# A change to a kernel

A Trainium2 kernel in Tile. Each change is traced through the code before it is run; then its result is given, and at the end why.

## The inputs

From the reference program:

~~~python
D_MODEL = 1024
BATCH = 1
SEQ = 256
DEPTH = 2
CHUNK = 64
HG_HEADS = 4
HG_DK = 128
HG_W = HG_HEADS * HG_DK
RET_HEADS = 4
RET_DK = 128
RET_DV = 256
RET_QK = RET_HEADS * RET_DK
RET_V = RET_HEADS * RET_DV
ML_HEADS = 4
ML_DK = 128
ML_DV = 256
ML_QK = ML_HEADS * ML_DK
ML_V = ML_HEADS * ML_DV
CONV_W = 4
D_FF = 4 * D_MODEL
EPS = 1e-6
GATE_CAP = 15.0
ROPE_BASE = 10000.0
N_EVEN = (DEPTH + 1) // 2
N_ODD = DEPTH // 2
EVEN_IN = 4 * HG_W + 2 * RET_QK + 2 * RET_V
EVEN_OUT = HG_W + RET_V
ODD_IN = 2 * ML_QK + 2 * ML_V + 2 * ML_HEADS
DEPTH_2 = 1
N_HEADS = 8
HEAD_DIM = 128
ATTN_WIDTH = N_HEADS * HEAD_DIM
CONV_WIDTH = 1024
CONV_K = 3
MOBA_BLOCK = 256
MOBA_TOPK = 3
Q_CHUNK = 8
N_BUCKETS = 32
MAX_DISTANCE = 128
IN_WIDTHS = (ATTN_WIDTH, ATTN_WIDTH, ATTN_WIDTH, ATTN_WIDTH,
             CONV_WIDTH, CONV_WIDTH, CONV_WIDTH, CONV_WIDTH,
             D_MODEL, D_MODEL)
IN_COLS = sum(IN_WIDTHS)
IN_OFFSETS = tuple(int(o) for o in np.cumsum(IN_WIDTHS)[:-1])
def setup_inputs(seed=0):
    out = dict(first_inputs(seed))
    for name, value in second_inputs(seed + 1).items():
        if name != "x":
            out[name + "_2"] = value
    return out
def setup_inputs(seed=0):
    import zlib
    import numpy as np
    out = dict(_drawn_inputs(seed))
    spreads = {}
    factors = {'hg_lower_bound': 2.934,
     'od_conv_b': 7.458,
     'norm_g_2': 8.0,
     'rel_bias_2': 64.0,
     'w_o_attn_2': 3.774}
    for name, (base, spread) in spreads.items():
        noise = np.random.default_rng([zlib.crc32(name.encode()), seed]).standard_normal(out[name].shape)
        drawn = base * np.exp(spread * noise) if base else spread * noise
        out[name] = __import__('jax').numpy.asarray(drawn.astype(out[name].dtype))
    for name, factor in factors.items():
        out[name] = (out[name] * factor).astype(out[name].dtype)
    return out
~~~

## The kernel

This version passes the check below. Parts that the changes do not touch are left out, as marked.

~~~python
import math
from contextlib import ExitStack
import numpy as np
import concourse.bass as bass
import concourse.tile as tile
from concourse import mybir
from concourse._compat import with_exitstack
F32 = mybir.dt.float32
F32R = mybir.dt.float32r
U32 = mybir.dt.uint32
AF = mybir.ActivationFunctionType
ALU = mybir.AluOpType
AX = mybir.AxisListType
D = 1024
S = 256
EPS = 1e-6
NEG = -1.0e30
# ... lines 18 to 24 stand in the diff
    def __init__(self, gen):
        self.gen = gen
        self.wake = 0.0
# ... lines 28 to 34 stand in the diff
        self.R = {}
        self.jobs = []
        self.cur = None
        self.fin = 0.0
        self.pump = lambda: None
# ... lines 40 to 45 left out
    def t(self, v):
        self.E["p"] = v
    @staticmethod
    def span(ap):
        step = ap.ap[0][0]
        lo = ap.offset % step if step else ap.offset
        n = 1
        for s, k in ap.ap[1:]:
            n += s * (k - 1)
# ... lines 55 to 61 stand in the diff
            return self.FROM_PE
        return self.OTHER
    def op(self, e, cost, writes=(), reads=()):
        st = self.E[e]
        if e != "p":
            st = max(st, self.t - 3000.0)
        for ap in reads:
            nm, lo, hi = self.span(ap)
            for l, h, t, w in self.W.get(nm, ()):
                if l < hi and lo < h:
                    st = max(st, t + self.lat(w, e))
        for ap in writes:
            nm, lo, hi = self.span(ap)
            for tab in (self.W, self.R):
                for l, h, t, w in tab.get(nm, ()):
                    if l < hi and lo < h:
                        st = max(st, t + self.lat(w, e))
        f = st + cost
        for ap in writes:
            nm, lo, hi = self.span(ap)
            self.W[nm] = [r for r in self.W.get(nm, ()) if not (lo <= r[0] and r[1] <= hi)] + [(lo, hi, f, e)]
            self.R[nm] = [r for r in self.R.get(nm, ()) if not (lo <= r[0] and r[1] <= hi)]
        for ap in reads:
            nm, lo, hi = self.span(ap)
            self.R[nm] = [r for r in self.R.get(nm, ()) if r[3] != e or not (lo <= r[0] and r[1] <= hi)] \
                + [(lo, hi, f, e)]
        self.E[e] = f
# ... lines 89 to 99 left out
    def came(self, ap, t):
        nm, lo, hi = self.span(ap)
        self.W[nm] = self.W.get(nm, []) + [(lo, hi, t, "d")]
    def start(self, gen):
        j = Job(gen)
        self.jobs.append(j)
        if self.cur is None:
            self.step(j)
        return j
    def step(self, j):
        self.cur = j
        self.fin = self.t
        try:
            d = next(j.gen)
            j.emitted = d == LAST
            j.wake = max(self.fin + MARGIN, self.t + (d or 0.0))
        except StopIteration:
            j.emitted = j.done = True
            self.jobs.remove(j)
        self.cur = None
    def run(self):
# ... lines 121 to 131 stand in the diff
        if lay == "tk":
            self.p = [t.rearrange("p (t k c) -> p t k c", t=2, k=k) for t in (hi, lo)]
        else:
            self.p = [t.rearrange("p (k c) -> p k c", k=k) for t in (hi, lo)]
    def l(self, i, T, kt):
        if self.lay == "tk":
            return self.p[i][:, T, kt, :]
        return self.p[i][:, kt, T * 128:(T + 1) * 128]
    def r(self, i, kt):
        if self.lay == "tk":
            return self.p[i][:, :, kt, :]
        return self.p[i][:, kt, :]
# ... lines 144 to 148 left out
    def r(self, i, kt):
        return self.a[kt // 4].r(i, kt % 4)
@with_exitstack
def tile_model(ctx: ExitStack, tc: tile.TileContext, I: dict, out: bass.AP, stop=None):
    nc = tc.nc
    sc = Sched()
    cpool = ctx.enter_context(tc.tile_pool(name="const", bufs=1))
# ... lines 156 to 165 left out
    def s4(dt=F32, n=1024):
        return pool.tile([128, n], dt, tag="s4", bufs=10, name=nm("s4_"))
    def s2(dt=F32, n=512):
        return pool.tile([128, n], dt, tag="s2", bufs=8, name=nm("s2_"))
    def small(n=8):
        return pool.tile([128, 16], F32, tag="sm", bufs=24, name=nm("sm_"))
    def mmb():
        t = psum.tile([128, 512], F32, tag="mm", bufs=4, name=nm("mm_"))
        sc.reuse("mm", 4, t)
        return t
    def axb():
        t = psum.tile([128, 512], F32, tag="ax", bufs=4, name=nm("ax_"))
        sc.reuse("ax", 4, t)
        return t
# ... lines 180 to 186 left out
    def A(o, i, f=AF.Copy, **kw):
        c = fs(i) / 1.2 + 90
        ptr = [kw[k] for k in ("bias", "scale") if isap(kw.get(k))]
        acc = [kw["accum_out"]] if isap(kw.get("accum_out")) else []
        c += 93 * len(ptr) + 93 * len(acc)
        if f in TABLES and TABLES[f] != sc.table:
            sc.table = TABLES[f]
            c += 1283
        sc.op("a", c, [o] + acc, [i] + ptr)
        nc.scalar.activation(o, i, f, **kw)
    def tt(o, a, b, op, e="v"):
        sc.op(e, fs(o) * (1.0417 if e == "v" else 2.1) + 70, [o], [a, b])
        (nc.vector if e == "v" else nc.gpsimd).tensor_tensor(out=o, in0=a, in1=b, op=op)
    def ts(o, a, s1, s2_, op0, op1=None, e="v"):
        ptr = [k for k in (s1, s2_) if isap(k)]
        sc.op(e, fs(o) * (0.55 if e == "v" else 1.1) + 70 + 40 * len(ptr), [o], [a] + ptr)
        kw = {} if op1 is None else {"op1": op1}
        (nc.vector if e == "v" else nc.gpsimd).tensor_scalar(
            out=o, in0=a, scalar1=s1, scalar2=s2_, op0=op0, **kw)
    def stt(o, a, s, b, op0, op1, **kw):
        sc.op("v", fs(o) * 1.0417 + 70 + (60 if isap(s) else 0), [o], [a, b] + ([s] if isap(s) else []))
        nc.vector.scalar_tensor_tensor(out=o, in0=a, scalar=s, in1=b, op0=op0, op1=op1, **kw)
    def rec(o, i):
        sc.op("v", fs(i) * 6.3 + 60, [o], [i])
        nc.vector.reciprocal(o, i)
# ... lines 212 to 217 left out
    def mm(o, l, r, start, stop_, c):
        sc.op("p", c, [o], [l, r])
        nc.tensor.matmul(o, l, r, start=start, stop=stop_)
    def tr(o, i, idt, c=107.0):
        sc.op("p", c, [o], [i, idt])
        nc.tensor.transpose(o, i, idt)
    def raw(ap, off, dims):
# ... lines 225 to 233 stand in the diff
    ones = cpool.tile([128, 128], F32R, name="ones")
    vec_in = pool.tile([84, 128], F32, tag="s2", bufs=8, name="vec_in")
    vec = cpool.tile([128, 84], F32, name="vec")
    lbv = cpool.tile([128, 8], F32, name="lbv")
    silc = cpool.tile([128, 8], F32, name="silc")
    ghg = cpool.tile([128, 128], F32, name="ghg")
    gret = cpool.tile([128, 256], F32, name="gret")
    gml = cpool.tile([128, 256], F32, name="gml")
# ... lines 242 to 256 stand in the diff
    def unit(ap):
        units.append(ap)
        return len(units) - 1
    def U(uid, fn):
# ... lines 261 to 272 stand in the diff
        if len(src.shape) == 3:
            load(t.rearrange("p (a c) -> p a c", a=src.shape[1]), src)
        else:
            load(t, src)
        raws[k] = t
        free = st["done"][k - RB] if k >= RB else 0.0
        st["dma"] = max(st["dma"], free + 2000.0) + 1480.0
        st["arrive"].append(st["dma"])
        sc.W[t.tensor.name] = [(0, 1024, st["dma"], "d")]
        st["load"] += 1
    def emit_split():
        k = st["split"]
        kind, val = order[k]
        t = raws.pop(k)
# ... lines 287 to 298 stand in the diff
            k = st["split"]
            if st["load"] < len(order) and st["load"] < k + RB:
                emit_load()
                continue
            if k >= len(order):
# ... lines 304 to 310 stand in the diff
    def need(uid):
        while uid not in tiles:
            if st["load"] <= st["split"]:
                emit_load()
            emit_split()
    def run_prog():
        last = {}
        for i, s_ in enumerate(prog):
            if s_[0] == "u":
                last[s_[1]] = i
        for i, (k, uid, fn) in enumerate(prog):
            if k == "f":
# ... lines 323 to 343 stand in the diff
    def units2(w, k0, nk):
        return [unit(w[(k0 + j) * 128:(k0 + j + 1) * 128, 0:1024]) for j in range(nk)]
    def blockA(w, c0, act, evac, alloc=None):
        us = units1(w, c0)
        ps = {}
        def fn(j):
            def g(u):
                for T in range(2):
                    if j == 0:
                        ps[T] = (alloc or mmb)()
                    for a in range(2):
                        mmA(ps[T], act(), T, 2 * j + a, u, a * 512, j == 0 and a == 0, j == 3 and a == 1)
            return g
        for j in range(4):
            U(us[j], fn(j))
        F(lambda: evac(ps))
    def blockA_half(w, c0, act, evac):
        us = units1(w, c0)
        for T in range(2):
            ps = {}
            def fn(j, T=T, ps=ps):
                def g(u):
                    if j == 0:
                        ps[0] = mmb()
                    for a in range(2):
                        mmA(ps[0], act(), T, 2 * j + a, u, a * 512, j == 0 and a == 0, j == 3 and a == 1)
                return g
            for j in range(4):
                U(us[j], fn(j))
            F(lambda T=T, ps=ps: evac(T, ps[0]))
    def stagA(wcs, act, evac, before=None):
        us = [units1(w, c) for w, c in wcs]
        for T in range(2):
# ... lines 377 to 390 left out
    def blockB(w, c0, act, evac, alloc=None, nk=8):
        us = units1(w, c0, 0, nk)
        ps = []
# ... lines 394 to 404 left out
        F(lambda: evac(ps))
    def junk():
        return pool.tile([128, 512], F32, tag="junk", bufs=1, name=nm("junk_"))
    class Stat:
        def __init__(self):
# ... lines 410 to 416 stand in the diff
            rec(self.ss[:, 4:5], self.ss[:, 3:4])
            return self.ss[:, 4:5]
    def new_act8():
        return Act(a8(F32R), a8(F32R), "tk", 8)
    def to_act(src, act, T, k0, n):
        pt = axb()
        for j in range(n):
            tr(pt[:, j * 128:(j + 1) * 128], src[:, j * 128:(j + 1) * 128], ident)
        p3 = pt[:, :n * 128].rearrange("p (k c) -> p k c", k=n)
        A(act.w(0, T, k0, n), p3)
        tt(act.w(1, T, k0, n), p3, act.w(0, T, k0, n).bitcast(F32), ALU.subtract)
    def pre(T, g, act, shift=None):
        s_ = Stat()
        s_.first(x[:, T, 0:512])
        rs = s_.second(x[:, T, 512:1024])
        for h in range(2):
            c = slice(h * 512, h * 512 + 512)
            hb = s2()
            stt(hb, x[:, T, c], rs, g[:, c], ALU.mult, ALU.mult)
            if shift is not None:
                tt(hb, hb, shift[:, c], ALU.add)
            yield
            to_act(hb, act, T, h * 4, 4)
        yield LAST
    def post(T, st_, yb, g):
        rs = st_.second(yb[1])
        for h in range(2):
# ... lines 444 to 450 stand in the diff
        if gpre is not None:
            yield from pre(T, gpre() , act(), shift() if shift else None)
    class Stage:
        def __init__(self):
            self.job = {}
            self.act = None
        def get(self):
            if self.act is None:
                self.act = new_act8()
            return self.act
        def before(self, T):
# ... lines 462 to 465 left out
    def out_stag(us, act_of, nxt, gpost, gpre, shift=None, ybanks=None, first=True):
        n = len(us)
        yb = ybanks if ybanks is not None else {}
        for T in range(2):
            st_ = []
            for h, j in row_order(n):
                def g(u, T=T, h=h, j=j):
                    if first and j == 0:
                        yb[T, h] = mmb()
                    act, kt = act_of(j)
                    mmA(yb[T, h], act, T, kt, u, h * 512, first and j == 0, j == n - 1)
                U(us[j], g)
                if (h, j) == (0, n - 1):
# ... lines 479 to 481 left out
                    F(f0)
            def f1(T=T, st_=st_):
                nxt.job[T] = sc.start(chain(T, st_[0], (yb[T, 0], yb[T, 1]), gpost(),
                                            gpre, nxt.get, shift))
            F(f1)
    w_ev = I["ev_w_in"][0]
    h0 = Stage()
# ... lines 489 to 507 stand in the diff
        tr(pt[:, 0:84], vec_in, ident[0:84, 0:84])
        A(vec, pt[:, 0:84])
        e = small(16)
        m = small()
        tt(m[:, 0:4], vec[:, 0:4], vec[:, 4:8], ALU.max)
        tt(m[:, 0:4], m[:, 0:4], vec[:, 8:12], ALU.max)
        tt(e[:, 0:12].rearrange("p (a b) -> p a b", a=3), vec[:, 0:12].rearrange("p (a b) -> p a b", a=3),
           bc(m[:, 0:4], 3), ALU.subtract)
        A(e[:, 0:12], e[:, 0:12], AF.Exp)
        tt(m[:, 0:4], e[:, 0:4], e[:, 4:8], ALU.add)
        tt(m[:, 0:4], m[:, 0:4], e[:, 8:12], ALU.add)
        rec(m[:, 4:8], m[:, 0:4])
        tt(lbv[:, 0:4], e[:, 0:4], m[:, 4:8], ALU.mult)
        ts(lbv[:, 4:8], lbv[:, 0:4], -1.0, 1.0, ALU.mult, ALU.add)
        A(e[:, 0:8], vec[:, 76:84], AF.Sigmoid)
        tt(silc, vec[:, 76:84], e[:, 0:8], ALU.mult)
        yield LAST
# ... lines 525 to 530 stand in the diff
            E1["v", T] = v
        else:
            s_ = E1["vg", 1][:, T * 512:T * 512 + 512]
            A(s_, ps, AF.Sigmoid)
            tt(s_, ps, s_, ALU.mult)
            tt(s_.rearrange("p (h c) -> p h c", h=4), s_.rearrange("p (h c) -> p h c", h=4), bc(ghg, 4),
# ... lines 537 to 541 left out
    def ev_f(ps):
        def job():
            KQ, QP = a8(), a8()
            E1["KQ"], E1["QP"] = KQ, QP
            sf = s4()
            nc.gpsimd.memset(QP[:, 0:1024], 0.0)
            for i in range(2):
                A(sf[:, i * 512:i * 512 + 512], ps[i], AF.Sigmoid)
            for h in range(4):
                c = slice(h * 256, h * 256 + 256)
                ts(sf[:, c], sf[:, c], lbv[:, 4 + h:5 + h], lbv[:, h:h + 1], ALU.mult, ALU.add)
            ts(KQ[:, 0:1024], sf, -1.0, 1.0, ALU.mult, ALU.add)
            yield
            A(QP[:, 1024:2048], sf, AF.Ln)
            yield LAST
        E1["fjob"] = sc.start(job())
    blockB(w_ev, 512, h0.get, ev_f)
    def ev_q(ps):
        def job():
            s_ = s4()
            for i in range(2):
                A(s_[:, i * 512:i * 512 + 512], ps[i], AF.Sigmoid)
                tt(E1["KQ"][:, 1024 + i * 512:1536 + i * 512], ps[i], s_[:, i * 512:i * 512 + 512], ALU.mult)
            yield
            yield from hgrn()
        sc.finish(E1["fjob"])
        E1["hg"] = sc.start(job())
    def hgrn():
# ... lines 570 to 572 left out
        for T in range(2):
# ... lines 574 to 583 left out
        for T in range(2):
            masked(7, T, part(KQ, 0), part(KQ, 1024))
        yield
        for l in range(8):
            h = 1 << l
            gn = 512 // h
            E = s4()
# ... lines 591 to 612 left out
        for T in range(2):
            po = axb()
# ... lines 615 to 627 left out
            rec(s_[:, 8:12], s_[:, 4:8])
            tt(y3, po.rearrange("p (h c) -> p h c", h=4), s_[:, 8:12, None].to_broadcast([128, 4, 128]), ALU.mult)
            tt(y, y, E1["g", T], ALU.mult)
            yield
            to_act(y, act, T, 0, 4)
        yield LAST
    blockB(w_ev, 0, h0.get, ev_q)
    def ret_consts():
# ... lines 636 to 645 stand in the diff
            def job():
                dst = s4()
                E1[key] = dst
                for T in range(2):
                    p3 = ps[T].rearrange("p (h c) -> p h c", h=4)
                    m1, m2 = s2(), s2()
                    a3, b3 = (m.rearrange("p (h c) -> p h c", h=4) for m in (m1, m2))
                    cs, sn = (E1[k][:, T * 128:T * 128 + 128] for k in ("cos", "sin"))
# ... lines 654 to 667 left out
    def ret_scores():
        def job():
# ... lines 670 to 700 left out
    def ret_out(b):
        def job():
            S0, S1 = E1["S0"], E1["S1"]
            for T in range(2):
                po = axb()
# ... lines 706 to 727 left out
    def ret_g(b):
        def evac(ps):
            def job():
                sg = [s2(), s2()]
                for T in range(2):
                    A(sg[T], ps[T], AF.Sigmoid)
                for T in range(2):
                    tt(sg[T], ps[T], sg[T], ALU.mult)
                    tt(sg[T], sg[T], E1["o", T, b], ALU.mult)
                    yield
                    to_act(sg[T], E1["act_r"], T, 4 * b, 4)
                yield LAST
# ... lines 740 to 743 left out
            E1["rg", b] = sc.start(job())
        return evac
    def start_o0():
        sc.finish(E1["sjob"])
        E1["o0"] = sc.start(ret_out(0))
    F(start_o0)
    blockA(w_ev, 4096, h0.get, ret_g(0))
    blockA(w_ev, 4608, h0.get, ret_g(1))
# ... lines 752 to 758 stand in the diff
    us_h = units2(w_o, 0, 4)
    us_r = units2(w_o, 4, 8)
    yb0 = {}
    F(lambda: sc.finish(E1["hg"]))
    for T in range(2):
# ... lines 764 to 774 left out
    def mlp(l, stage, nxt, gpost, gpre, shift=None, ada=None):
        w1, w2 = I["mlp_w1"][l], I["mlp_w2"][l]
        Z = {}
# ... lines 778 to 781 left out
        def evac_a(T, b, ps):
            def job():
# ... lines 784 to 793 left out
                hi, lo = (Z[b].p[i][:, :, T * 128:T * 128 + 128] for i in range(2))
# ... lines 795 to 798 left out
        def evac_b(b):
            def evac(ps):
                def job():
                    Z[b] = z_tile(b)
                    for i in range(2):
                        r, s_ = s2(), s2()
                        A(r, ps[i], AF.Relu)
                        tt(s_, r, r, ALU.mult)
                        hi, lo = (Z[b].p[k][:, 2 * i:2 * i + 2, :].rearrange("p k c -> p (k c)") for k in range(2))
                        A(hi, r, AF.Square)
                        tt(lo, s_, hi.bitcast(F32), ALU.subtract)
                    yield LAST
# ... lines 811 to 824 left out
        stagA([(w1, 0), (w1, 512)], stage.get, evac_a, stage.before)
        for b in range(2, 8):
            blockB(w1, b * 512, stage.get, evac_b(b), axb)
            if b == 3:
                F(gains([k for k in (gpost, gpre) if k is not None]))
# ... lines 830 to 835 stand in the diff
    mlp(0, m0, o_in, ("g", 0, 3), ("g", 1, 0))
    marks["m0"] = (len(prog), o_in)
    w_od = I["od_w_in"][0]
    E2 = {}
    def od_v(T, b, ps):
        if b == 0:
            E2["v", T] = s4(n=1028)
            nc.gpsimd.memset(E2["v", T].rearrange("p (h c) -> p h c", h=4)[:, :, 256:257], 1.0)
        A(E2["v", T].rearrange("p (h c) -> p h c", h=4)[:, 2 * b:2 * b + 2, 0:256],
          ps.rearrange("p (h c) -> p h c", h=2))
    def od_gate_w():
        raw_w = s2()[:, 0:64]
        E2["gw"] = gw = pool.tile([128, 2, 8, 36], F32R, tag="gw", name="gw")
        nc.vector.memset(gw.bitcast(F32), 0.0)
        r3 = raw_w.rearrange("p (k c) -> p k c", k=8)
        load(r3, w_od[:, 3072:3080].rearrange("(k p) c -> p k c", p=128))
        for i in range(2):
# ... lines 853 to 858 stand in the diff
            ts(gb[32 * i:32 * i + 4, 1:2], gb[32 * i:32 * i + 4, 0:1], 1.0 / 15.0, None, ALU.mult)
    def od_gates():
        gw, gb = E2["gw"], E2["gb"]
        pg = axb()
        act = o_in.get()
        for kt in range(8):
            for i, (a, b) in enumerate(((0, 0), (1, 0), (0, 1))):
                mm(pg[0:36, 0:256], gw[:, a, kt, :], act.r(b, kt), kt == 0 and i == 0, kt == 7 and i == 2, 109.0)
        def job():
# ... lines 868 to 894 left out
            pc = axb()
            for T in range(2):
                for i, src in enumerate((a, B)):
                    tr(pc[:, T * 8 + i * 4:T * 8 + i * 4 + 4], src[:, T * 128:T * 128 + 128], ident[0:4, 0:4], 64.0)
            col = pool.tile([128, 16], F32, tag="col", name="col")
# ... lines 900 to 909 stand in the diff
                for k in range(2):
                    h = 2 * i + k
                    mm(pm[:, k * 256:k * 256 + 256], sel[:, h * 128:h * 128 + 128], ig, True, True, 432.0)
                W0 = s2()
                if i == 0:
                    E2["W1t"] = s2()
                W1 = E2["W1t"][:, i * 256:i * 256 + 256]
                for k in range(2):
                    h = 2 * i + k
                    stt(W0[:, k * 256:k * 256 + 256], pm[:, k * 256:k * 256 + 256], col[:, h:h + 1], mneg,
                        ALU.add, ALU.min)
                    stt(W1[:, k * 128:k * 128 + 128], pm[:, k * 256 + 128:k * 256 + 256], col[:, 8 + h:9 + h],
                        mneg[:, 0:128], ALU.add, ALU.min)
                A(W0, W0, AF.Exp)
                A(W1, W1, AF.Exp)
# ... lines 925 to 932 stand in the diff
            def job():
                y, s_ = s4(), s4()
                xs = s4()
                for i in range(2):
                    A(xs[:, i * 512:i * 512 + 512], ps[i])
                for c in range(4):
                    kc = o + c
                    p_ = ps[c // 2][:, (c % 2) * 256:(c % 2) * 256 + 256]
                    A(y[:, c * 256:c * 256 + 256], p_, AF.Identity, scale=vec[:, 12 + 24 + kc:13 + 24 + kc],
                      bias=vec[:, 44 + kc:45 + kc])
# ... lines 943 to 956 left out
    blockB(w_od, 0, o_in.get, od_qk("q", 0, 1.0))
    def od_k_evac(ps):
        od_qk("k", 4, 128.0 ** -0.5)(ps)
        E2["act"] = new_act8()
        def job():
            while not (E2["qjob"].done and E2["kjob"].done and E2["gjob"].done):
# ... lines 963 to 972 stand in the diff
                h = 2 * i + kk
                mm(sp[:, kk * 256:kk * 256 + 256], k[:, h * 256:h * 256 + 128], q[:, h * 256:h * 256 + 256],
                   True, True, 432.0)
            tt(E2["W0", i], sp, E2["W0", i], ALU.mult)
            sp = axb()
            for kk in range(2):
                h = 2 * i + kk
# ... lines 980 to 1036 stand in the diff
    def od_act(j):
        return E2["act"], j
    def od_out():
# ... lines 1040 to 1046 stand in the diff
                        yb[T, h] = mmb()
                    mmA(yb[T, h], E2["act"], T, j, u, h * 512, j == 0, j == 7)
                U(us_o[j], g)
                if (h, j) == (0, 7):
                    def f0(T=T, st_=st_):
                        st_.append(Stat())
                        st_[0].first(yb[T, 0])
                    F(f0)
            def f1(T=T, st_=st_):
                m1.job[T] = sc.start(chain(T, st_[0], (yb[T, 0], yb[T, 1]), G["g", 1, 1],
                                           lambda: G["g", 1, 2], m1.get))
            F(f1)
    od_out()
    marks["s8"] = (len(prog), m1)
    MOD = {}
    ada_units = [(k, c) for k in range(8) for c in range(3)]
    def ada_use(k, c):
# ... lines 1064 to 1069 stand in the diff
            else:
                stt(acc, t, silc[:, k:k + 1], acc, ALU.mult, ALU.add)
# ... lines 1072 to 1090 stand in the diff
            MOD[("shift", "scale", "gate")[c]] = dst
            yield
    y_in = Stage()
    marks["mlp1"] = (len(prog), None)
    mlp(1, m1, y_in, ("g", 1, 3), None, ada=lambda: MOD["scale"], shift=lambda: MOD["shift"])
    w_in = I["w_in_2"][0]
    E3 = {}
    stop3 = len(prog)
    marks["m1"] = (len(prog), y_in)
    def l3_v(T, b, ps):
# ... lines 1101 to 1115 stand in the diff
        scr = dram.tile([8, 128, 384], F32, name="scr")
        load(scr, bm[0:8, None, :].to_broadcast([8, 128, 384]))
        E3["bias"] = a8().rearrange("p (h c) -> p h c", h=8)
        load(E3["bias"], bass.AP(tensor=scr.tensor, offset=scr.offset + 127,
                                 ap=[[383, 128], [128 * 384, 8], [1, 256]]))
        yield LAST
    def silu_fm(ps, dst):
# ... lines 1123 to 1133 left out
    for b in range(2):
        blockB(w_in, 3072 + 512 * b, y_in.get, l3_g(b))
    def l3_q(b):
        def evac(ps):
            E3["q", b] = s4()
            for i in range(2):
                A(E3["q", b][:, i * 512:i * 512 + 512], ps[i], AF.Copy, scale=128.0 ** -0.5)
# ... lines 1141 to 1156 stand in the diff
        po = None
        for hh in range(4):
            h = 4 * b + hh
            o = hh * 256
            sp = axb()
            mm(sp[:, 0:128], q[:, o:o + 128], k[:, o:o + 128], True, True, 216.0)
            mm(sp[:, 128:384], q[:, o + 128:o + 256], k[:, o:o + 256], True, True, 432.0)
# ... lines 1164 to 1183 left out
            if hh % 2 == 0:
                po = axb()
# ... lines 1186 to 1188 left out
            if hh % 2 == 1:
                ob = s2()
                tt(ob, po, E3["g", b][:, (hh - 1) * 256:(hh + 1) * 256], ALU.mult)
                hi, lo = (E3["oT"].p[i][:, h - 1:h + 1, :].rearrange("p k c -> p (k c)") for i in range(2))
# ... lines 1193 to 1198 left out
    def conv_half(b):
# ... lines 1200 to 1204 left out
        def cx(ps):
            def job():
# ... lines 1207 to 1229 left out
        def cg(ps):
            def job():
                g = s4()
                t_ = a8(F32R)
                act = Act(t_[:, 0:1024], t_[:, 1024:2048], "kt", 4)
                E3["cT", b] = act
                silu_fm(ps, g)
                for i in range(2):
                    c = slice(i * 512, i * 512 + 512)
                    tt(g[:, c], g[:, c], K["y"][:, c], ALU.mult)
                    k0 = 2 * i
                    hi, lo = (act.p[n][:, k0:k0 + 2, :].rearrange("p k c -> p (k c)") for n in range(2))
                    A(hi, g[:, c])
                    tt(lo, g[:, c], hi.bitcast(F32), ALU.subtract)
                yield LAST
# ... lines 1245 to 1263 left out
    def wo_conv(b):
        def evac(ps):
            def job():
                if b == 0:
                    E3["mT"] = Act(a8(F32R), a8(F32R), "kt", 8)
                ma, mc = E3["ma", b], E3["mc", b]
                for i in range(2):
                    c = slice(i * 512, i * 512 + 512)
                    tt(mc[:, c], ps[i], mc[:, c], ALU.mult)
                    tt(ma[:, c], ma[:, c], mc[:, c], ALU.add)
                    k0 = 4 * b + 2 * i
                    hi, lo = (E3["mT"].p[n][:, k0:k0 + 2, :].rearrange("p k c -> p (k c)") for n in range(2))
                    A(hi, ma[:, c])
                    tt(lo, ma[:, c], hi.bitcast(F32), ALU.subtract)
                yield LAST
# ... lines 1279 to 1316 left out
    for T in range(2):
# ... lines 1318 to 1326 left out
        def ff(T=T):
# ... lines 1328 to 1339 left out
    for s_ in prog:
# ... lines 1341 to 1343 left out
    if "mlp1" in marks and stop in (None, "m1"):
        lo_, hi_ = marks["mlp1"][0], marks["m1"][0]
        us_m = [s_[1] for s_ in prog[lo_:hi_] if s_[0] == "u"]
        us_m = sorted(set(us_m), key=us_m.index)
        for n, kc in enumerate(ada_units):
            slots.setdefault(us_m[4 + 2 * n], []).append(kc)
        def mod_start():
            while any(k == "ada" for k, _ in order[st["split"]:]):
                if st["load"] <= st["split"]:
# ... lines 1353 to 1359 stand in the diff
        order.append(("w", uid))
        for k, c in slots.get(uid, []):
            order.append(("ada", (w_ada[k * 128:k * 128 + 128, c * 1024:c * 1024 + 1024], ada_use(k, c))))
    run_prog()
_INS = ["x", "norm_g", "hg_lower_bound", "ev_w_in", "ev_hg_norm_g", "ev_ret_norm_g", "ev_w_out", "od_w_in",
        "od_conv_w", "od_conv_b", "od_gate_b", "od_ml_norm_g", "od_w_out", "mlp_w1", "mlp_w2", "c_2", "norm_g_2",
        "w_ada_2", "b_ada_2", "w_in_2", "conv_w_2", "w_o_attn_2", "w_o_conv_2", "w_out_2", "rel_bias_2", "final_g_2"]
_OUTS = [((1, 256, 1024), "float32")]
def _constants():
# ... lines 1369 to 1372 left out
    cos, sin = np.cos(ang).astype(f4), np.sin(ang).astype(f4)
    i = np.arange(128)
    s_, t_ = i[:, None], i[None, :]
    masks = np.zeros((128, 8, 128), f4)
# ... lines 1377 to 1382 left out
    decay = np.zeros((128, 4, S), np.float64)
# ... lines 1384 to 1386 left out
    mneg = np.where(dist >= 0, 0.0, NEG)
    sel = np.zeros((4, 4, 128), f4)
# ... lines 1389 to 1426 left out
~~~

## The check

Each version is built for the chip and then run in the instruction-level simulator with its race detector on. The run must end, and the outputs must be finite and agree with the reference within bounds. A version can fail by a data race, a semaphore race, a deadlock, NaN or inf, wrong values, a read of memory that it has not written, or a refusal by the build. The simulator fills memory that was never written with NaN and refuses most reads of bytes that still belong to an earlier tile. Tile gives a tile its slot at its first write; tiles of one tag take their slots in the order in which the code first writes them, while other ready work may be reordered; a deadlock over slots is found when the kernel is built.

## Change 1, to the kernel above

~~~diff
--- before.py
+++ after.py
@@ -18,7 +18,10 @@
 NU = 8
 RB = 5
 TAIL = 2
+WARM = 14
 MARGIN = 100.0
+AHEAD = 2
+POOL_BIAS = 0.0
 LAST = -1.0
 TABLES = {AF.Sigmoid: "s", AF.Tanh: "s", AF.Exp: "e", AF.Ln: "l", AF.Sqrt: "q"}
 class Job:
@@ -28,7 +31,8 @@
         self.emitted = False
         self.done = False
 class Sched:
-    TO_PE, FROM_PE, OTHER = 250.0, 280.0, 130.0
+    TO_PE, FROM_PE, OTHER = 260.0, 310.0, 160.0
+    SAME = {"p": 0.0, "v": 130.0, "a": 40.0, "g": 100.0, "d": 0.0}
     def __init__(self):
         self.E = {"a": 0.0, "v": 0.0, "g": 0.0, "p": 0.0}
         self.W = {}
@@ -55,7 +59,7 @@
         return ap.tensor.name, lo, lo + n
     def lat(self, a, b):
         if a == b:
-            return 0.0
+            return self.SAME[a]
         if b == "p":
             return self.TO_PE
         if a == "p":
@@ -121,11 +125,11 @@
         for j in list(self.jobs):
             if not j.done and j.wake <= self.t:
                 self.step(j)
+        self.pump()
     def finish(self, j):
         while not j.emitted:
             self.t = max(self.t, min(k.wake for k in self.jobs))
             self.run()
-            self.pump()
 class Act:
     def __init__(self, hi, lo, lay, k):
         self.lay = lay
@@ -225,9 +229,9 @@
         return bass.AP(tensor=ap.tensor, offset=ap.offset + off, ap=[list(ap.ap[0])] + [list(d) for d in dims])
     def bc(ap2, n):
         return ap2[:, None, :].to_broadcast([ap2.shape[0], n, ap2.shape[1]])
-    def load(o, i):
+    def load(o, i, q=None):
         sc.came(o, max(sc.E["p"], 0.0) + 4000.0)
-        nc.sync.dma_start(o, i)
+        (q or nc.sync).dma_start(o, i)
     x = cpool.tile([128, 2, D], F32, name="x")
     ident = cpool.tile([128, 128], F32, name="ident")
     epst = cpool.tile([128, 1], F32, name="epst")
@@ -242,15 +246,14 @@
     xr = I["x"][0].rearrange("(t p) d -> p t d", p=128)
     for h in range(2):
         load(x[:, 0, h * 512:(h + 1) * 512], xr[:, 0, h * 512:(h + 1) * 512])
-    load(ident, I["k_ident"])
     nc.vector.memset(epst, EPS)
-    def gain(ap):
+    def gain(ap, q=None):
         t = s4()
-        load(t, ap.partition_broadcast(128))
+        load(t, ap.partition_broadcast(128), q)
         return t
     ng = I["norm_g"]
     G = {("g", 0, 0): gain(ng[0, 0])}
-    load(x[:, 1, :], xr[:, 1, :])
+    load(ident, I["k_ident"])
     units = []
     prog = []
     marks = {}
@@ -261,12 +264,16 @@
         prog.append(("u", uid, fn))
     def F(fn):
         prog.append(("f", None, fn))
+    LOAD_X1 = 2
     st = dict(load=0, split=0, live=0, arrive=[], done=[], dma=6000.0)
     raws = {}
+    used = set()
     tiles = {}
     order = []
     def emit_load():
         k = st["load"]
+        if k == LOAD_X1:
+            load(x[:, 1, :], xr[:, 1, :])
         kind, val = order[k]
         t = pool.tile([128, 1024], F32, tag="raw", bufs=RB, name=nm("raw_"))
         src = units[val] if kind == "w" else val[0]
@@ -287,12 +294,14 @@
         if kind == "w":
             u = pool.tile([128, 2, 1024], F32R, tag="u", bufs=NU, name=nm("u_"))
             A(u[:, 0, :], t)
-            tt(u[:, 1, :], t, u[:, 0, :].bitcast(F32), ALU.subtract)
+            hi_t = sc.E["a"] + sc.OTHER
+            fv, fg = max(sc.E["v"], hi_t) + 1137.0, max(sc.E["g"], hi_t) + 2220.0
+            tt(u[:, 1, :], t, u[:, 0, :].bitcast(F32), ALU.subtract, "g" if fg < fv + POOL_BIAS else "v")
             tiles[val] = u
             st["live"] += 1
         else:
             val[1](t)
-        st["done"].append(sc.E["v"])
+        st["done"].append(max(sc.E["v"], sc.E["a"] + 1300.0))
         st["split"] += 1
     def pump():
         while True:
@@ -304,7 +313,11 @@
                 return
             if order[k][0] == "w" and st["live"] >= NU:
                 return
-            if st["arrive"][k] > sc.t + 1500:
+            if st["live"] - len(used) >= AHEAD:
+                if st["arrive"][k] > sc.t + 300 or sc.E["a"] > sc.t + 800 or \
+                        min(sc.E["v"], sc.E["g"] + 1100.0) > sc.t + 500:
+                    return
+            elif st["arrive"][k] > sc.t + 1500:
                 return
             emit_split()
     sc.pump = pump
@@ -323,21 +336,23 @@
                 fn()
             else:
                 need(uid)
+                used.add(uid)
                 fn(tiles[uid])
                 if last[uid] == i:
+                    used.discard(uid)
                     del tiles[uid]
                     st["live"] -= 1
             pump()
     def mmA(ps, act, T, kt, u, off, start, stop_):
         hi, lo = act.l(0, T, kt), act.l(1, T, kt)
-        mm(ps, hi, u[:, 0, off:off + 512], start, False, 213.4)
-        mm(ps, hi, u[:, 1, off:off + 512], False, False, 213.4)
-        mm(ps, lo, u[:, 0, off:off + 512], False, stop_, 213.4)
+        mm(ps, hi, u[:, 0, off:off + 512], start, False, 216.3)
+        mm(ps, hi, u[:, 1, off:off + 512], False, False, 216.3)
+        mm(ps, lo, u[:, 0, off:off + 512], False, stop_, 216.3)
     def mmB(ps, act, kt, u, off, start, stop_):
         wh, wl = u[:, 0, off:off + 128], u[:, 1, off:off + 128]
-        mm(ps, wh, act.r(0, kt), start, False, 108.0)
-        mm(ps, wh, act.r(1, kt), False, False, 108.0)
-        mm(ps, wl, act.r(0, kt), False, stop_, 108.0)
+        mm(ps, wh, act.r(0, kt), start, False, 109.0)
+        mm(ps, wh, act.r(1, kt), False, False, 109.0)
+        mm(ps, wl, act.r(0, kt), False, stop_, 109.0)
     def units1(w, c0, k0=0, nk=8):
         return [unit(w[(k0 + 2 * j) * 128:(k0 + 2 * j + 2) * 128, c0:c0 + 512]
                      .rearrange("(a p) c -> p a c", p=128)) for j in range(nk // 2)]
@@ -410,7 +425,7 @@
             self.ss = small()
         def first(self, ap):
             A(junk(), ap, AF.Square, accum_out=self.ss[:, 0:1])
-            ts(self.ss[:, 2:3], self.ss[:, 0:1], 1.0 / D, EPS, ALU.mult, ALU.add)
+            A(self.ss[:, 2:3], self.ss[:, 0:1], AF.Identity, bias=epst, scale=1.0 / D)
         def second(self, ap):
             A(junk(), ap, AF.Square, accum_out=self.ss[:, 1:2])
             A(self.ss[:, 3:4], self.ss[:, 1:2], AF.Sqrt, bias=self.ss[:, 2:3], scale=1.0 / D)
@@ -444,7 +459,7 @@
             c = slice(h * 512, h * 512 + 512)
             t = s2()
             stt(t, yb[h], rs, g[:, c], ALU.mult, ALU.mult)
-            tt(x[:, T, c], x[:, T, c], t, ALU.add)
+            tt(x[:, T, c], x[:, T, c], t, ALU.add, "g" if h == 0 else "v")
         yield
     def chain(T, st_, yb, gpost, gpre, act, shift=None):
         yield from post(T, st_, yb, gpost)
@@ -489,19 +504,25 @@
     E1 = {}
     def setup():
         nc.vector.memset(ones.bitcast(F32), 1.0)
+        A(small()[:, 0:1], epst, AF.Sqrt)
+        warm = axb()
+        for _ in range(WARM):
+            nc.tensor.matmul(warm.rearrange("p (a c) -> p a c", a=4), ones, bc(ones, 4), start=True, stop=True)
+        sc.t = 1200.0 + WARM * 427.0
+        for T in range(2):
+            h0.job[T] = sc.start(pre(T, G["g", 0, 0], h0.get()))
+    def small_loads():
         rows = [(I["hg_lower_bound"], 12), (I["od_conv_w"][0], 32), (I["od_conv_b"], 8),
                 (I["conv_w_2"][0], 24), (I["c_2"], 8)]
         o = 0
         for ap, n in rows:
-            load(vec_in[o:o + n, :], ap.rearrange("a (b p) -> (a b) p", p=128))
+            load(vec_in[o:o + n, :], ap.rearrange("a (b p) -> (a b) p", p=128), nc.gpsimd)
             o += n
         E1["masks"] = s4().rearrange("p (l c) -> p l c", l=8)
-        load(E1["masks"], I["k_masks"])
-        load(ghg, I["ev_hg_norm_g"][0].partition_broadcast(128))
-        load(gret, I["ev_ret_norm_g"][0].partition_broadcast(128))
-        load(gml, I["od_ml_norm_g"][0].partition_broadcast(128))
-        for T in range(2):
-            h0.job[T] = sc.start(pre(T, G["g", 0, 0], h0.get()))
+        load(E1["masks"], I["k_masks"], nc.gpsimd)
+        load(ghg, I["ev_hg_norm_g"][0].partition_broadcast(128), nc.gpsimd)
+        load(gret, I["ev_ret_norm_g"][0].partition_broadcast(128), nc.gpsimd)
+        load(gml, I["od_ml_norm_g"][0].partition_broadcast(128), nc.gpsimd)
     F(setup)
     def vec_job():
         pt = axb()
@@ -525,6 +546,8 @@
     def ev_first(T, b, ps):
         if T == 0:
             E1["vg", b] = s4()
+            if b == 0:
+                small_loads()
         if b == 0:
             v = E1["vg", 0][:, T * 512:T * 512 + 512]
             A(v, ps)
@@ -636,10 +659,10 @@
         t_ = s2()
         E1["cos"] = t_[:, 0:256]
         E1["sin"] = t_[:, 256:512]
-        load(E1["cos"].rearrange("p (t c) -> p t c", t=2), I["k_cos"].rearrange("(t p) c -> p t c", p=128))
-        load(E1["sin"].rearrange("p (t c) -> p t c", t=2), I["k_sin"].rearrange("(t p) c -> p t c", p=128))
+        load(E1["cos"].rearrange("p (t c) -> p t c", t=2), I["k_cos"].rearrange("(t p) c -> p t c", p=128), nc.gpsimd)
+        load(E1["sin"].rearrange("p (t c) -> p t c", t=2), I["k_sin"].rearrange("(t p) c -> p t c", p=128), nc.gpsimd)
         E1["decay"] = s4()
-        load(E1["decay"].rearrange("p (h t) -> p h t", h=4), I["k_decay"])
+        load(E1["decay"].rearrange("p (h t) -> p h t", h=4), I["k_decay"], nc.gpsimd)
     F(ret_consts)
     def rope_evac(key):
         def evac(ps):
@@ -752,7 +775,7 @@
     def gains(keys):
         def f():
             for k in keys:
-                G[k] = gain(ng[k[1], k[2]] if k[0] == "g" else I[k[0]])
+                G[k] = gain(ng[k[1], k[2]] if k[0] == "g" else I[k[0]], nc.gpsimd)
         return f
     F(gains([("g", 0, 1), ("g", 0, 2)]))
     w_o = I["ev_w_out"][0]
@@ -830,6 +853,8 @@
             w2_block(b - 2)
         us = units2(w2, 24, 8)
         F(lambda: [sc.finish(zj[b, T]) for b in (6, 7) for T in range(2)])
+        if ada is not None:
+            F(lambda: sc.finish(MOD["job"]))
         out_stag(us, lambda j: (Z[6 + j // 4], j % 4), nxt, lambda: G[gpost],
                  (lambda: G[gpre]) if gpre is not None else ada, ybanks=yb, first=False, shift=shift)
     o_in = Stage()
@@ -853,6 +878,10 @@
             c, s_ = slice(32 * i, 32 * i + 4), r3[:, :, 4 * i:4 * i + 4]
             A(gw[:, 0, :, c], s_)
             tt(gw[:, 1, :, c], s_, gw[:, 0, :, c].bitcast(F32), ALU.subtract)
+        E2["mneg"] = s2()[:, 0:256]
+        load(E2["mneg"], I["k_mneg"], nc.gpsimd)
+        E2["sel"] = s2()[0:4, :]
+        load(E2["sel"], I["k_sel"], nc.gpsimd)
         E2["gb"] = gb = pool.tile([36, 2], F32, tag="gb", name="gb")
         for i in range(2):
             load(gb[32 * i:32 * i + 4, 0:1], I["od_gate_b"][0, i].rearrange("(h o) -> h o", o=1))
@@ -900,10 +929,7 @@
             cp(col, pc[:, 0:16])
             E2["col"] = col
             E2["negM"] = ig
-            mneg = s2()[:, 0:256]
-            load(mneg, I["k_mneg"])
-            sel = s2()[0:4, :]
-            load(sel, I["k_sel"])
+            mneg, sel = E2["mneg"], E2["sel"]
             yield
             for i in range(2):
                 pm = axb()
@@ -925,8 +951,12 @@
                 E2["W0", i], E2["W1", i] = W0, W1
                 yield
         E2["gjob"] = sc.start(job())
+    def od_og(T, b, ps):
+        if b == 0:
+            E2["sg", T] = s4()
+        A(E2["sg", T][:, b * 512:b * 512 + 512], ps, AF.Sigmoid)
     F(od_gate_w)
-    stagA([(w_od, 1024), (w_od, 1536)], o_in.get, od_v, o_in.before)
+    stagA([(w_od, 2048), (w_od, 2560)], o_in.get, od_og, o_in.before)
     F(od_gates)
     def od_qk(key, o, scale):
         def evac(ps):
@@ -963,10 +993,8 @@
                 yield 300.0
             yield from mix()
         E2["mix"] = sc.start(job())
-    E2["out_done"] = set()
     def mix():
         q, k = E2["q"], E2["k"]
-        SW = {}
         for i in range(2):
             sp = axb()
             for kk in range(2):
@@ -980,57 +1008,50 @@
                 mm(sp[:, kk * 128:kk * 128 + 128], k[:, h * 256 + 128:h * 256 + 256],
                    q[:, h * 256 + 128:h * 256 + 256], True, True, 216.0)
             tt(E2["W1", i], sp[:, 0:256], E2["W1", i], ALU.mult)
+            yield
+    def mix_out(T):
         yield
         col = E2["col"]
+        po = []
+        for h in range(4):
+            i, kk = h // 2, h % 2
+            p_ = axb()
+            po.append(p_)
+            vv = [E2["v", t][:, h * 257:h * 257 + 257] for t in range(T + 1)]
+            if T == 0:
+                mm(p_[:, 0:257], E2["W0", i][:, kk * 256:kk * 256 + 128], vv[0], True, True, 434.0)
+            else:
+                mm(p_[:, 0:257], E2["W0", i][:, kk * 256 + 128:kk * 256 + 256], vv[0], True, False, 434.0)
+                mm(p_[:, 0:257], E2["W1", i][:, kk * 128:kk * 128 + 128], vv[1], False, True, 434.0)
+        s_ = small()
         for i in range(2):
-            for T in range(2):
-                if i == 0:
-                    E2["ot", T] = s4()
-                y = E2["ot", T][:, i * 512:i * 512 + 512]
-                s_ = small(16)
-                po = []
-                for kk in range(2):
-                    h = 2 * i + kk
-                    p_ = axb()
-                    po.append(p_)
-                    vv = [E2["v", t][:, h * 257:h * 257 + 257] for t in range(2)]
-                    if T == 0:
-                        mm(p_[:, 0:257], E2["W0", i][:, kk * 256:kk * 256 + 128], vv[0], True, True, 434.0)
-                    else:
-                        mm(p_[:, 0:257], E2["W0", i][:, kk * 256 + 128:kk * 256 + 256], vv[0], True, False, 434.0)
-                        mm(p_[:, 0:257], E2["W1", i][:, kk * 128:kk * 128 + 128], vv[1], False, True, 434.0)
-                for kk in range(2):
-                    h = 2 * i + kk
-                    ts(s_[:, kk:kk + 1], po[kk][:, 256:257], -1.0, col[:, T * 8 + 4 + h:T * 8 + 5 + h],
-                       ALU.mult, ALU.max)
-                    tt(s_[:, kk:kk + 1], po[kk][:, 256:257], s_[:, kk:kk + 1], ALU.max)
-                rec(s_[:, 2:4], s_[:, 0:2])
-                for kk in range(2):
-                    A(junk()[:, 0:256], po[kk][:, 0:256], AF.Square, scale=s_[:, 2 + kk:3 + kk],
-                      accum_out=s_[:, 4 + kk:5 + kk])
-                A(s_[:, 6:8], s_[:, 4:6], AF.Sqrt, bias=epst, scale=1.0 / 256)
-                rec(s_[:, 8:10], s_[:, 6:8])
-                tt(s_[:, 10:12], s_[:, 8:10], s_[:, 2:4], ALU.mult)
-                for kk in range(2):
-                    stt(y[:, kk * 256:kk * 256 + 256], po[kk][:, 0:256], s_[:, 10 + kk:11 + kk], gml,
-                        ALU.mult, ALU.mult)
-                E2["o", T, i] = y
-                E2["out_done"].add((T, i))
-                yield
+            for h in (2 * i, 2 * i + 1):
+                ts(s_[:, h:h + 1], po[h][:, 256:257], -1.0, col[:, T * 8 + 4 + h:T * 8 + 5 + h], ALU.mult, ALU.max)
+                tt(s_[:, h:h + 1], po[h][:, 256:257], s_[:, h:h + 1], ALU.max)
+            c = slice(2 * i, 2 * i + 2)
+            r_ = small()
+            rec(r_[:, c], s_[:, c])
+            for h in (2 * i, 2 * i + 1):
+                A(junk()[:, 0:256], po[h][:, 0:256], AF.Square, scale=r_[:, h:h + 1], accum_out=s_[:, 4 + h:5 + h])
+            A(s_[:, 8 + 2 * i:10 + 2 * i], s_[:, 4 + 2 * i:6 + 2 * i], AF.Sqrt, bias=epst, scale=1.0 / 256)
+            rec(r_[:, 4 + 2 * i:6 + 2 * i], s_[:, 8 + 2 * i:10 + 2 * i])
+            tt(r_[:, 4 + 2 * i:6 + 2 * i], r_[:, 4 + 2 * i:6 + 2 * i], r_[:, c], ALU.mult)
+            y = s2()
+            for h in (2 * i, 2 * i + 1):
+                yc = slice((h % 2) * 256, (h % 2) * 256 + 256)
+                stt(y[:, yc], po[h][:, 0:256], r_[:, 4 + h:5 + h], gml, ALU.mult, ALU.mult)
+            tt(y, y, E2["sg", T][:, i * 512:i * 512 + 512], ALU.mult)
+            yield
+            to_act(y, E2["act"], T, 4 * i, 4)
+        yield LAST
     blockB(w_od, 512, o_in.get, od_k_evac)
-    def od_og(T, b, ps):
-        def job():
-            sg = s2()
-            A(sg, ps, AF.Sigmoid)
-            while (T, b) not in E2["out_done"]:
-                yield 200.0
-            tt(sg, sg, E2["o", T, b], ALU.mult)
-            yield
-            to_act(sg, E2["act"], T, 4 * b, 4)
-            yield LAST
-        E2["og", T, b] = sc.start(job())
-    blockA(w_od, 2048, o_in.get, lambda ps: [od_og(T, 0, ps[T]) for T in range(2)])
-    blockA_half(w_od, 2560, o_in.get, lambda T, ps: od_og(T, 1, ps))
+    def od_v2(T, b, ps):
+        od_v(T, b, ps)
+        if b == 1:
+            if T == 0:
+                sc.finish(E2["mix"])
+            E2["og", T] = sc.start(mix_out(T))
+    stagA([(w_od, 1024), (w_od, 1536)], o_in.get, od_v2)
     F(gains([("g", 1, 1), ("g", 1, 2)]))
     m1 = Stage()
     us_o = units2(I["od_w_out"][0], 0, 8)
@@ -1040,7 +1061,7 @@
         yb = {}
         for T in range(2):
             st_ = []
-            F(lambda T=T: (sc.finish(E2["og", T, 0]), sc.finish(E2["og", T, 1])))
+            F(lambda T=T: sc.finish(E2["og", T]))
             for h, j in row_order(8):
                 def g(u, T=T, h=h, j=j):
                     if j == 0:
@@ -1064,6 +1085,9 @@
         def f(t):
             if "acc" not in MOD:
                 MOD["acc"] = [s4() for _ in range(3)]
+                MOD["g2"] = gain(I["norm_g_2"][0], nc.gpsimd)
+                for i in range(3):
+                    MOD["b", i] = gain(I["b_ada_2"][0, i * 1024:i * 1024 + 1024], nc.gpsimd)
             acc = MOD["acc"][c]
             if k == 0:
                 ts(acc, t, silc[:, 0:1], None, ALU.mult)
@@ -1072,19 +1096,19 @@
         return f
     def mod_job():
         acc = MOD["acc"]
-        g2 = gain(I["norm_g_2"][0])
+        g2 = MOD["g2"]
         for c in range(3):
-            dst = gain(I["b_ada_2"][0, c * 1024:c * 1024 + 1024])
+            dst = MOD["b", c]
             for h in range(2):
                 src = acc[c][:, h * 512:h * 512 + 512]
                 cs = slice(h * 512, h * 512 + 512)
                 hl = s4(F32R)
                 A(hl[:, 0:512], src)
                 tt(hl[:, 512:1024], src, hl[:, 0:512].bitcast(F32), ALU.subtract)
-                yield
+                yield 1500.0
                 pm = axb()
-                mm(pm, ones, hl[:, 0:512], True, False, 213.4)
-                mm(pm, ones, hl[:, 512:1024], False, True, 213.4)
+                mm(pm, ones, hl[:, 0:512], True, False, 216.3)
+                mm(pm, ones, hl[:, 512:1024], False, True, 216.3)
                 tt(dst[:, cs], pm, dst[:, cs], ALU.add)
                 if c == 1:
                     stt(dst[:, cs], dst[:, cs], 1.0, g2[:, cs], ALU.add, ALU.mult)
@@ -1101,15 +1125,17 @@
         if b == 0:
             E3["v", T] = s4()
         A(E3["v", T][:, b * 512:b * 512 + 512], ps)
+    def bias_load():
+        E3["oh"] = oh = s2()[:, 0:384]
+        E3["rb"] = rb = small()[:, 0:8]
+        E3["bm"] = bm = s2()[:, 0:384]
+        load(oh[0:32, :], I["k_onehot"], nc.gpsimd)
+        load(rb[0:32, :], I["rel_bias_2"], nc.gpsimd)
+        load(bm[0:8, :], I["k_bmask"], nc.gpsimd)
+    F(bias_load)
     stagA([(w_in, 2048), (w_in, 2560)], y_in.get, l3_v, y_in.before)
     def bias_job():
-        oh = s2()[:, 0:384]
-        rb = small()[:, 0:8]
-        bm = s2()[:, 0:384]
-        load(oh[0:32, :], I["k_onehot"])
-        load(rb[0:32, :], I["rel_bias_2"])
-        load(bm[0:8, :], I["k_bmask"])
-        yield
+        oh, rb, bm = E3["oh"], E3["rb"], E3["bm"]
         pb = axb()
         mm(pb[0:8, 0:384], rb[0:32, 0:8], oh[0:32, :], True, True, 640.0)
         tt(bm[0:8, :], pb[0:8, 0:384], bm[0:8, :], ALU.add)
@@ -1141,16 +1167,16 @@
         return evac
     def l3_k(b):
         def evac(ps):
-            E3["k", b] = s4()
-            for i in range(2):
-                A(E3["k", b][:, i * 512:i * 512 + 512], ps[i])
             if b == 0:
                 E3["oT"] = Act(a8(F32R), a8(F32R), "kt", 8)
             prev = E3.get("att")
-            E3["att"] = sc.start(attn(b, prev))
+            E3["att"] = sc.start(attn(b, prev, ps))
         return evac
-    def attn(b, prev):
-        yield 200.0
+    def attn(b, prev, ps):
+        E3["k", b] = s4()
+        for i in range(2):
+            A(E3["k", b][:, i * 512:i * 512 + 512], ps[i])
+        yield
         while not E3["bjob"].done or (prev is not None and not prev.done):
             yield 300.0
         q, k, bt = E3["q", b], E3["k", b], E3["bias"]
@@ -1353,7 +1379,7 @@
                     emit_load()
                 emit_split()
             MOD["job"] = sc.start(mod_job())
-        k_mod = next(i for i, s_ in enumerate(prog) if s_[0] == "u" and s_[1] == us_m[-6])
+        k_mod = next(i for i, s_ in enumerate(prog) if s_[0] == "u" and s_[1] == us_m[-12])
         prog.insert(k_mod, ("f", None, mod_start))
     w_ada = I["w_ada_2"][0]
     for uid in first:
~~~

### Trace

1. The hunks, in order.
   - Constants `WARM`, `AHEAD` and `POOL_BIAS` are added, the latencies change, and a `SAME` table enters `lat`.
   - `self.pump()` moves from `finish` into `run`.
   - `load` and `gain` take a queue argument.
   - The load of `x[:, 1, :]` leaves the preamble. `emit_load` now issues it when `k == LOAD_X1` (2). `ident` moves later.
   - `emit_split` may put the low half of a `u` tile (8 slots) on GpSimd. `pump` gains a look-ahead limit and `used`.
   - `Stat.first` uses a ScalarE Identity with `bias=epst`. Half of the `x` update in `post` goes to GpSimd.
   - `setup` gets 14 warm matmuls into an `ax` bank and starts `pre` for both T. The small loads move to `small_loads`, called in `ev_first`.
   - The constants of `ret_consts` and the gains go on the gpsimd queue. A `finish(MOD["job"])` is added.
   - `mneg` and `sel` move to `od_gate_w`. The order of `od_og` and `od_v` is swapped, and `mix_out` replaces part of `mix`.
   - `MOD["g2"]` and `MOD["b", i]` are made in `ada_use`, `bias_load` is split off, `attn` writes `k`, and `k_mod` moves to `us_m[-12]`.

2. `SAME` has keys p, v, a, g and d, and `lat` indexes it with an engine letter only when both match. `came` records "d" and `op` is called with a, v, g or p. No missing key arises. These numbers shape trace order only.

3. Does `pump` inside `run` recurse? `emit_split` issues only ScalarE, VectorE or GpSimd work, and the ada function does the same. The lines after `self.E[e] = f` in `op` are left out, so the callers of `run` there are not visible. `finish` called both `run` and `pump` before, so this path closes for `finish`.

4. GpSimd split: `tt(u[:, 1, :], t, u[:, 0, :].bitcast(F32), ALU.subtract, "g")` has all three operands in SBUF. The Trainium skill's PSUM page bars GpSimd from PSUM, and none is touched here. In `post`, `tt(x[:, T, c], x[:, T, c], t, ALU.add, "g")` has `x` and `t` from `s2`, both SBUF. Legal.

5. `Stat.first`: `A(self.ss[:, 2:3], self.ss[:, 0:1], AF.Identity, bias=epst, scale=1.0 / D)` gives ss/D + EPS, the same value as the removed `ts`. `epst` is memset in the preamble. Closed.

6. Who writes `x[:, 1, :]` before its first read? The preamble keeps
   `load(x[:, 0, h * 512:(h + 1) * 512], xr[:, 0, ...])` for h = 0 and 1, which covers T = 0 only. The old `load(x[:, 1, :], xr[:, 1, :])` is deleted there. The sole remaining load is in `emit_load`:
   `k = st["load"]` / `if k == LOAD_X1: load(x[:, 1, :], xr[:, 1, :])`.
   `st["load"]` starts at 0, so calls one and two see k = 0 and 1. Only the third call, k = 2, issues the load.

7. Who calls `emit_load`? The callers are `pump`, `need` and `mod_start`. The first possible trip comes from `run_prog`. Its body builds `last`, then walks `prog`: for kind "f" it calls `fn()`, for a unit it calls `need(uid)` and `fn(tiles[uid])`, and `pump()` stands after that. No `pump` or `need` stands before entry 0. After `for uid in first:` only `order.append` lines precede `run_prog()`. `order` is empty until that loop, so nothing could be loaded earlier.

8. What is entry 0? `prog = []` is followed by definitions. The first append at the level of the body is `F(setup)`, after `h0 = Stage()` and `E1 = {}`. The insertion at `k_mod` is far later. Entry 0 is `setup`, with `st["load"] == 0`.

9. `setup` by hand:
   - memset of `ones`.
   - `A(small()[:, 0:1], epst, AF.Sqrt)`.
   - `warm = axb()`, then 14 direct `nc.tensor.matmul` calls, which bypass `sc.op`.
   - `sc.t = 1200.0 + 14 * 427.0 = 7178`. The setter only does `self.E["p"] = v`.
   - T = 0: `sc.start(pre(0, ...))`. `start` does `if self.cur is None: self.step(j)`, and `step` calls `next(j.gen)`. `pre` emits `first(x[:, 0, 0:512])`, `second(x[:, 0, 512:1024])` and an `stt`, then yields. `step` sets `cur` back to None and does not call `run`.
   - T = 1: `start` steps at once again. `s_.first(x[:, 1, 0:512])` emits `A(junk(), ap, AF.Square, accum_out=...)`, then `second(x[:, 1, 512:1024])` and `stt(hb, x[:, 1, c], rs, ...)`.
   
   All of these read `x[:, 1, :]` with no write traced before them.

10. Could a hidden line rescue the order? `axb` calls `sc.reuse`, whose body is left out, and so is the end of `op`. If `op` ran `run` for ScalarE or VectorE with `cur` None, then `emit_split`, whose `A` comes before `st["split"] += 1`, would re-enter itself through the new `pump` and pop the same key from `raws` twice. That reading does not fit. A call for "p" only is not reached in `setup`. Only `sc.reuse` is unseen, and its printed use concerns bank bookkeeping. `get` reaches `new_act8`, which only makes tiles.

11. Does Tile turn the later DMA into the source of the read? Dependencies come from access history in traced order. A DMA traced after the read is a write-after-read and waits for the read. The ScalarE Square therefore sees bytes nothing wrote on every schedule. `x` is a bufs=1 constant tile and only its T = 0 half is written by then.

12. Remaining places, briefly.
    - Warm matmul: `ones` as stationary, `bc(ones, 4)` as [128, 4, 128] moving. The output is 512 fp32, one 2 KiB bank, each with `start=True`, and never read. This fits the PSUM bank limit.
    - `small_loads` runs at T == 0, b == 0, before the `ghg` read at b == 1. The start of `vec_job` is in lines left out.
    - `mix_out`: `po` holds 4 `ax` banks. `vv` for T = 0 uses only `E2["v", 0]`, which `od_v` wrote at T = 0. The banks' last reads precede each half's `to_act`, but for i = 0 the banks of h = 2 and 3 are still unread when `to_act` takes a fifth `axb`. That tile reuses the slot of h = 0, whose reads are already traced. Closed.
    - `MOD["g2"]` and `MOD["b", i]` add four `s4` tiles beside three accumulators, against 10 slots. The total live count depends on omitted lines. The possible slot problem stays unproved.
    - `mneg` and `sel` are loaded in `od_gate_w` before `od_gates`. `oh`, `rb` and `bm` are loaded in `bias_load` before `bias_job`. Closed.

13. Weighing: the certain fault is in steps 6 to 11. `pre(1)` is emitted in program entry 0 and reads `x[:, 1, :]`, while its DMA waits for the third `emit_load`. It is among the earliest instructions and does not depend on the schedule. The slot pressure of step 12 is only possible. The NaN fill would carry into the sums, but the root and first event is the read of unwritten SBUF. The forecast is a failure by a read of never-written memory, with the unseen `reuse` body as the only doubt.

Verdict before the run: it reads memory that it has not written, or goes out of bounds (chance of passing: 12 in 100).

### Result

The version read memory that it had not written, or went out of bounds.

~~~text
RuntimeError: Attempt to read data for sbuf tensor x_68 (id: 6) accessed memory that's uninitialized
~~~

## Trying a fix

Steps 6 to 11 found it: x_68 in the message is the tile `x`, whose T = 1 half `setup` reads before `emit_load` reaches `k == LOAD_X1`. The repair can trace loads 0 to 2 before `pre(1)`, which keeps this transfer behind two weight loads.

~~~diff
--- before.py
+++ after.py
@@ -504,4 +504,6 @@
     E1 = {}
     def setup():
+        while st["load"] <= LOAD_X1:
+            emit_load()
         nc.vector.memset(ones.bitcast(F32), 1.0)
         A(small()[:, 0:1], epst, AF.Sqrt)
~~~

The loop calls `emit_load` three times after `order` is filled, so the write of `x[:, 1, :]` precedes its readers in the trace. Three raw tiles fit in `RB` = 5 slots, and later calls continue at 3. The modelled arrival of 4000 lies before the warm clock of 7178, so the order of jobs should hardly move. A hidden second fault remains possible, likely around `vec_job`, whose start is left out, or in the later reordered stages; the build already got past slot allocation. Chance of passing: 82 in 100.

The patched version passed the check.

The pass confirms that tracing loads 0 to 2 inside `setup` supplies the missing write; the patched version was not run on a chip. The patch cures the fault and gives up no part of the change: the transfer still follows two weight loads. By the code, the loop could also stand just before the `pre` loop, and the preamble's own load would supply the write as well, though without the delay behind the weight loads. The other hunks passed only together, so none is proven alone.

## Why change 1 failed

The deciding rule is that a producer must be traced before its reader. It comes from how Tile tracks dependencies, by access history in traced order, together with the order of the code. Before the change, `setup` already started `pre` for both T, and the preamble's own load of the T = 1 half protected these lines.

By the code, a chip would be harmed too: the first norm of rows 128 to 255 would use whatever SBUF held.

The trace in hindsight. Steps 6 to 9 decided it: load on the third call, `setup` at entry 0 with the count at 0, and both `pre` jobs stepped at once.

Step 10: "Only `sc.reuse` is unseen" is false; the end of `op` is left out as well, as that step itself says. Its argument against a rescue there was inference over left-out lines. Step 13 repeats the slip where it names the `reuse` body as the only doubt. Step 2 is false in saying that the latencies shape trace order only: they feed the clocks in `sc.E`, and `emit_split` now compares `fg` with `fv` from those clocks to choose GpSimd or VectorE. The result settles that neither hidden part loaded the half in time.

The recount 1200 + 14 * 427 = 7178 holds, as do four `s4` tiles beside three accumulators. The `s4` pressure left open in step 12 stands unchanged in the patched version, so it did not fail the check.

To carry over. When a preamble load is moved behind a counter in a lazy emitter, compare the call count at the first traced reader with the counter value that triggers the load, even where the reader itself has not moved.
